# A change to a kernel

A Trainium2 kernel in raw Bass for eight cores. Each change is traced through the code before it is run; then its result is given, and at the end why.

## The inputs

From the reference program:

~~~python
D_MODEL = 1024
BATCH = 16
SEQ = 2048
DEPTH = 2
CHUNK = 64
D_PLE = 256
EPS = 1e-6
A_HEADS = 8
A_HEAD_DIM = 64
A_WIDTH = A_HEADS * A_HEAD_DIM
A_LEFT_CHUNKS = 8
A_BAND = (A_LEFT_CHUNKS + 1) * CHUNK
REL_MAX = 128
B_HEADS = 4
B_NOPE = 128
B_ROPE = 64
B_VDIM = 128
B_WIDTH = B_HEADS * B_VDIM
Q_LORA = 256
KV_LORA = 128
ROPE_THETA = 10000.0
Q_BLOCK = 128
MAX_POS_OFFSET = 4096
D_MIX = A_WIDTH + B_WIDTH
IN_SIZES = (A_WIDTH, A_WIDTH, A_WIDTH, A_WIDTH, Q_LORA, KV_LORA, B_ROPE, B_WIDTH)
D_IN = 4 * A_WIDTH + Q_LORA + KV_LORA + B_ROPE + B_WIDTH
kernel_name = "hybrid_chunked_relpos_mla_trunk"
def setup_inputs(seed: int = 0) -> dict:
    key = jax.random.key(seed)
    ks = jax.random.split(key, 20)
    f32 = jnp.float32
    nrm = lambda k, shape, fan_in: jax.random.normal(k, shape, f32) * (fan_in ** -0.5)
    gain = lambda k, shape: 1.0 + 0.05 * jax.random.normal(k, shape, f32)
    x = jax.random.normal(ks[0], (BATCH, SEQ, D_MODEL), f32)
    p = jax.random.normal(ks[1], (DEPTH, BATCH, SEQ, D_PLE), f32)
    offs = jax.random.randint(ks[2], (BATCH, 1), 0, MAX_POS_OFFSET, dtype=jnp.int32)
    positions = (jnp.arange(SEQ, dtype=jnp.int32)[None, :] + offs).astype(jnp.int32)
    return {
        "x": x,
        "p": p,
        "positions": positions,
        "norm_mix": gain(ks[3], (DEPTH, D_MODEL)),
        "w_in": nrm(ks[4], (DEPTH, D_MODEL, D_IN), D_MODEL),
        "rel_bias": 0.5 * jax.random.normal(ks[5], (DEPTH, A_HEADS, 2 * REL_MAX + 1), f32),
        "g_q": gain(ks[6], (DEPTH, Q_LORA)),
        "w_uq": nrm(ks[7], (DEPTH, Q_LORA, B_HEADS * (B_NOPE + B_ROPE)), Q_LORA),
        "g_kv": gain(ks[8], (DEPTH, KV_LORA)),
        "w_ukv": nrm(ks[9], (DEPTH, KV_LORA, B_HEADS * (B_NOPE + B_VDIM)), KV_LORA),
        "w_out": nrm(ks[10], (DEPTH, D_MIX, D_MODEL), D_MIX),
        "norm_ple": gain(ks[11], (DEPTH, D_MODEL)),
        "w_pe": nrm(ks[12], (DEPTH, D_PLE, D_MODEL), D_PLE),
        "w_pg": nrm(ks[13], (DEPTH, D_MODEL, D_MODEL), D_MODEL),
        "b_pg": 0.02 * jax.random.normal(ks[14], (DEPTH, D_MODEL), f32),
        "norm_final": gain(ks[15], (D_MODEL,)),
    }
~~~

## The kernel

This version passes the check below. Parts that the changes do not touch are left out, as marked.

~~~python
import contextlib
import numpy as np
import concourse.bass as bass
import concourse.mybir as mybir
from concourse.bass_utils import run_bass_kernel_spmd
F32 = mybir.dt.float32
BF16 = mybir.dt.bfloat16
I32 = mybir.dt.int32
AF = mybir.ActivationFunctionType
ALU = mybir.AluOpType
NCORES = 8
SEQ = 2048
# ... lines 13 to 22 left out
T_QA, T_KA, T_VA, T_GA, T_CQ, T_CKV, T_KR, T_GB = 0, 4, 8, 12, 16, 18, 19, 20
NTILE = 24
W1_ORDER = (16, 18, 20, 22, 8, 10, 4, 6, 0, 2, 12, 14)
SCORE_BANKS = (2, 3, 7)
# ... lines 27 to 31 left out
class Counts:
# ... lines 33 to 36 left out
    def up(self, name, *key):
        self.value[name] = self.value.get(name, 0) + 1
        self.when[(name,) + key] = self.value[name]
        return self.handles.get(name), 1
    def landed(self, name, *key):
        self.value[name] = self.value.get(name, 0) + 16
        self.when[(name,) + key] = self.value[name]
        return self.handles.get(name), 16
    def same(self, name, key, other):
        self.when[(name,) + key] = self.when[(name,) + other]
    def at(self, name, *key):
        return name, self.when[(name,) + key] if self.handles else 1
class NoInstruction:
    def then_inc(self, sem, n):
        return self
class Stream:
# ... lines 53 to 57 left out
    def wait_ge(self, name, value):
        if self.h is None or self.passed.get(name, 0) >= value:
            return
        self.passed[name] = value
        if self.next_wait is not None and self.next_wait[0] != name:
            self.h.wait_ge(self.counts.handles[self.next_wait[0]], self.next_wait[1])
        self.next_wait = (name, value)
# ... lines 65 to 76 left out
    def matmul(self, out, lhsT, rhs, start, stop, skip=False):
        return self.place(lambda h: h.matmul(out, lhsT=lhsT, rhs=rhs, start=start, stop=stop, skip_group_check=skip))
    def transpose(self, out, in_, ident):
        return self.place(lambda h: h.transpose(out, in_, ident))
    def act(self, out, in_, func, scale=1.0, bias=None):
        if bias is None:
            return self.place(lambda h: h.activation(out=out, in_=in_, func=func, scale=scale))
        return self.place(lambda h: h.activation(out=out, in_=in_, func=func, scale=scale, bias=bias))
    def tt(self, out, in0, in1, op):
        return self.place(lambda h: h.tensor_tensor(out=out, in0=in0, in1=in1, op=op))
# ... lines 87 to 101 left out
    def dma(self, out, in_):
        return self.place(lambda h: h.dma_start(out=out, in_=in_))
# ... lines 104 to 130 left out
class Pace:
# ... lines 132 to 137 left out
        self.ring = [0.0] * len(SCORE_BANKS)
        self.turn = 0
# ... lines 140 to 146 left out
    def on_act(self, after, us):
        self.act = max(self.act, after + self.LAG) + us
        return self.act + 0.1
    def on_dve(self, after, us):
        self.dve = max(self.dve, after + self.LAG) + us
        return self.dve + 0.1
# ... lines 153 to 157 left out
    def take_ring(self, free):
        self.ring[self.turn % len(self.ring)] = free
        self.turn += 1
# ... lines 161 to 167 left out
    def spend(self, pe, act, steps):
        for s in steps:
            kind = s[0]
            if kind == "z":
                _, l, _, tile, part = s
# ... lines 173 to 177 left out
                elif part == 1:
# ... lines 179 to 189 left out
                    elif T_KA <= tile < T_VA:
                        self.take_round(self.on_dve(self.pe, 0.7))
                    elif tile < T_KA:
                        self.take_round(max(self.on_act(self.pe, 0.6), self.on_dve(self.pe, 0.7)))
                    else:
                        self.take_round(self.on_dve(self.on_act(self.pe, 0.6), 0.7))
            elif kind in ("lsum", "xrow", "lrow", "absorb", "out"):
                self.pe = max(self.pe, self.next_round()) + {"lsum": 0.35, "absorb": 0.25, "out": 1.73}.get(kind, 0.15)
                us = {"lsum": 0.3, "absorb": 0.7, "out": 0.7}.get(kind)
                self.take_round(self.on_dve(self.pe, us) if us else self.on_act(self.pe, 0.3))
            elif kind in ("lq", "ltr", "xsum"):
                self.pe = max(self.pe, self.ring[self.turn % len(self.ring)]) + {"lq": 0.43, "ltr": 0.3, "xsum": 0.4}[kind]
                if kind == "ltr" or (kind == "lq" and s[3] % 2 == 0):
                    self.take_ring(self.on_act(self.pe, 0.6))
# ... lines 204 to 213 stand in the diff
                self.on_dve(0.0, 2.0)
            elif kind in ("xsq", "hcast"):
                self.on_act(0.0, 0.55)
            elif kind == "gsq":
                self.on_act(0.0, 0.55)
# ... lines 219 to 221 left out
    def when(self, s):
# ... lines 223 to 225 left out
        bank = self.ring[self.turn % len(self.ring)]
        return bank if s[0] == "scores" else max(bank, self.done[s])
# ... lines 228 to 299 left out
    after = [[] for _ in range(nu + 8)]
    last_a = max(k for k in range(nu) if units[k][0] == "a")
    for k, (kind, hh, j, last) in enumerate(units):
# ... lines 303 to 317 left out
def project_steps(l, n):
    def z(tile):
        act = 0.0 if tile == T_KR or T_KA <= tile < T_VA else 1.0 if l == 0 and T_CQ <= tile < T_CKV else 0.5
        return [(0.86, 0.0, [("z", l, n, tile, 0)]), (0.86, act, [("z", l, n, tile, 1)])]
    absorb = [(0.25, 0.0, [("absorb", l, kc)]) for kc in range(2)]
    one = absorb + [(0.0, 0.0, [("tables", l, 0)])] if l > 0 and n == 0 else []
    one += z(T_CQ) + z(T_CQ + 1) + z(T_CKV) + z(T_GB)
    one += [(0.3, 0.0, [("lsum", l, n)])] + z(T_GB + 1) + [(0.15, 0.2, [("lrow", l, n)] + ([("fills",)] if l == 0 and n == 0 else []))]
    one += z(T_GB + 2) + z(T_GB + 3)
# ... lines 327 to 351 stand in the diff
        if l == 0:
            more = {sums[0]: ("xsum", n + 1, 1), sums[1]: ("xsum", n + 1, 0), sums[1] + 1: ("xpow", l, n + 1), row: ("xrow", l, n + 1)}
            for c in range(4):
                more[squares[0] + c] = ("xsq", n + 1, 4 + c)
                more[squares[1] + c] = ("xsq", n + 1, c)
        else:
            more = {end - 46: ("xpow", l, n + 1), end - 43: ("xrow", l, n + 1)}
        for i, s in more.items():
            put[i] = (0.4 if s[0] == "xsum" else 0.1, 0.5 if s[0] == "xsq" else 0.2, s)
        if start:
            for k in range(12):
                steps[k + 1][2].append(("rope", 0, k) if k < 11 else ("sin", 0))
                steps[end - 32 + k][2].append(("rope", 1, k) if k < 11 else ("sin", 1))
            steps[end - 19][2].append(("bload", 0, 0))
# ... lines 366 to 436 left out
def plan():
    steps = [("begin",)] + [("xsq", 0, c) for c in range(4)] + [("xsum", 0, 0)] + [("xsq", 0, c) for c in range(4, 8)]
    steps += [("xsum", 0, 1), ("xpow", 0, 0), ("xrow", 0, 0)] + [("xout", 0, 0, c) for c in range(8)] + [("w0",)]
    for l in range(2):
        one, two = project_steps(l, 0)
        for _, _, s in one + two:
            steps += s
        for n in range(1, NG):
            ta, tb = attention_steps(l, n - 1)
            one, two = project_steps(l, n)
# ... lines 447 to 469 left out
def banks(steps):
    table = {}
    turn = [0, 0, 0, 0]
    wide = False
    def take(key, which, ring):
        table[key] = ring[turn[which] % len(ring)]
        turn[which] += 1
    for s in steps:
        kind = s[0]
        if kind == "z" and s[4] in (0, 2):
            wide = False
# ... lines 481 to 491 stand in the diff
                take(s + (1,), 0, ROUND_BANKS)
        elif kind in ("out", "gate", "grow", "frow"):
            if kind == "gate":
                wide = True
            if wide:
                take(s, 1, WIDE_BANKS)
            else:
                take(s, 0, ROUND_BANKS)
        elif kind == "emit":
            take(s, 2, EMB_BANKS)
    return table
def build_program():
    nc = bass.Bass("TRN2", target_bir_lowering=False)
    def din(name, shape, dt):
        return nc.dram_tensor(name, shape, dt, kind="ExternalInput").ap()
    def dscr(name, shape, dt):
        return nc.dram_tensor(name, shape, dt, kind="Internal").ap()
# ... lines 509 to 515 left out
    w_qr_d = din("w_qr", [2, 128, 2, 512], F32)
# ... lines 517 to 527 left out
    BANK = banks(PLAN)
    EMUL = {0: (0, 256, 128), 1: (0, 384, 0), 2: (128, 512, 0), 3: (256, 512, 0), 4: (0, 128, 256)}
    EMUL0 = {0: (0, 256, 128), 1: (128, 384, 128), 2: (256, 512, 128), 3: (384, 512, 128)}
    top = contextlib.ExitStack()
    def SB(name, shape, dt):
        return top.enter_context(nc.sbuf_tensor("sb_" + name, shape, dt))
    with top:
        PSA = top.enter_context(nc.psum_tensor("psa", [128, 8 * 512], F32))
        PS = [PSA[:, i * 512:(i + 1) * 512] for i in range(8)]
# ... lines 537 to 543 stand in the diff
        SG = SB("sg", [128, 3 * 2048], BF16)
        KA = SB("ka", [128, 4096], BF16)
        QA = SB("qa", [128, 4096], BF16)
        VA = SB("va", [128, 2, 4, 520], BF16)
        CKT = SB("ckt", [128, 5, 1024], BF16)
        CKV = SB("ckvt", [128, 20, 130], BF16)
        ONA = SB("ona", [128, 2048], BF16)
        ONB = SB("onb", [128, 2048], BF16)
        MX = SB("mx", [128, 8, 512], BF16)
        PTB = SB("pt", [128, 4096], BF16)
        SC = SB("sc", [128, 8192], BF16)
        CS = SB("cs", [128, 2, 512], F32)
        XS = SB("xs", [128, 4096], BF16)
        RB = SB("rb", [128, 2, 512], F32)
# ... lines 558 to 575 left out
        def scf(i):
            return SC[:, i * 1024:(i + 1) * 1024].bitcast(F32)
# ... lines 578 to 590 left out
        CQN = [ptv(6), ptv(7)]
# ... lines 592 to 651 left out
        STAT = {}
        turn = 0
# ... lines 654 to 660 left out
        def slab_before(l, n):
            return (l, n - 1) if n > 0 else (l - 1, NG - 1)
        C = Counts()
        def tensor_program(h):
            pe = Stream(h, C)
            free = {}
            def open_bank(bank):
                for ev in free.pop(bank, ()):
                    pe.wait_ge(*C.at(*ev))
# ... lines 670 to 689 left out
            def banded_scores(l, n, k, hh, ti, bank):
                c, half = hh // 2, hh % 2
                if k < 2:
                    if (l, n) == (0, 0):
                        pe.wait_ge(*C.at("gmem", "ckv"))
                    pe.wait_ge(*C.at("aproj", l, n, "qa", T_QA + 3))
                    pe.wait_ge(*C.at("dproj", l, n, T_QA + 3))
                tl = TILES[n][ti]
                for i, (j, q0, q1) in enumerate(tl):
                    ring = n % 2 if j >= 0 else (n + 1) % 2
                    a = ring * 2048 + c * 512 + j % 4 * 128
                    m = pe.matmul(PS[bank][:, q0 * 128:q1 * 128], KA[:, a:a + 128], qav[:, c, half, q0 * 128:q1 * 128], True, True)
                    if i == len(tl) - 1:
# ... lines 703 to 708 stand in the diff
                          True, False)
                pe.matmul(PS[bank][:, c0:SL], CKT[:, slot, 512 + jj * 128:512 + (jj + 1) * 128],
                          QB[:, q + 2048 + hh * 512 + c0:q + 2048 + (hh + 1) * 512], False, True).then_inc(*C.up("psc", l, n, k))
            def banded_values(l, n, k, hh, ti, state):
                if ti == 0:
                    state["left"] = [5 if n % NSL else q + 1 for q in range(4)]
                    open_bank(ACC_A)
                pe.wait_ge(*C.at("dmul", l, n, k))
                tl = TILES[n][ti]
                for j, q0, q1 in tl:
                    ring = n % 2 if j >= 0 else (n + 1) % 2
# ... lines 720 to 736 left out
            for s in PLAN:
                kind = s[0]
                if kind == "z":
                    _, l, n, tile, part = s
# ... lines 741 to 745 left out
                        free[bank] = [("aproj", l, n, "va", tile - T_VA)]
                    else:
                        zgroup(l, n, tile, range(part * 4, part * 4 + 4), bank)
                        free[bank] = [("dproj", l, n, tile)]
                        if T_CQ <= tile < T_CKV:
                            free[bank] = [("aproj", l, n, "cq", tile - T_CQ)]
                        elif T_QA <= tile < T_KA:
                            free[bank] = [("aproj", l, n, "qa", tile), ("dproj", l, n, tile)]
# ... lines 754 to 776 left out
                elif kind == "lsum":
# ... lines 778 to 780 left out
                    for j in range(4):
                        for i in range(2):
                            pe.wait_ge(*(C.at("dproj", l, n, "sq", i) if l > 0 else C.at("aproj", l, n, "sq", i)))
                            sq = SQ[:, i, :] if l > 0 else CQN[i]
                            pe.matmul(PS[bank][:, j:j + 1], sq[:, j * 128:(j + 1) * 128], ones_b[:, 0:1], i == 0, i == 1)
                    for j in range(4):
                        pe.wait_ge(*C.at("aproj", l, n, "sq", 2))
# ... lines 788 to 807 left out
                elif kind == "absorb":
                    _, l, kc = s
# ... lines 810 to 817 left out
                    m.then_inc(*C.up("plat", *s))
                    free[bank] = [("dproj",) + s]
                elif kind == "ltr":
# ... lines 821 to 823 left out
                    pe.wait_ge(*C.at("dproj", l, n, "ckt"))
                    for j in range(4):
                        m = pe.transpose(PSB[bank][:, j * 128:(j + 1) * 128], CKT[:, n % 5, j * 128:(j + 1) * 128], ident_b[:])
                    m.then_inc(*C.up("plat", *s))
                    free[bank] = [("aproj", l, n, "ckv")]
                elif kind == "lq":
                    _, l, n, hh = s
                    bank = BANK[s]
                    open_bank(bank)
                    pe.wait_ge(*C.at("dproj", "absorb", l, 1))
                    for kc in range(2):
                        pe.wait_ge(*C.at("dproj", l, n, "cqn", kc))
                        m = pe.matmul(PS[bank], wabs[:, kc, hh * 128:(hh + 1) * 128], CQN[kc], kc == 0, kc == 1)
                    m.then_inc(*C.up("plat", *s))
# ... lines 838 to 852 stand in the diff
                    bank = BANK[s]
                    open_bank(bank)
                    if u == "a":
                        banded_scores(l, n, k, hh, j, bank)
                    else:
                        latent_scores(l, n, k, hh, j, bank)
# ... lines 859 to 889 left out
                elif kind == "bmix":
# ... lines 891 to 894 left out
                    pe.wait_ge(*C.at("aproj", "btail", l, n, hh))
# ... lines 896 to 898 left out
                elif kind == "out":
# ... lines 900 to 903 left out
                    for kc in range(8):
                        pe.wait_ge(*C.at(f"wo{kc // 2}", l))
# ... lines 906 to 965 left out
        def scalar_program(h):
# ... lines 967 to 970 left out
            turn = 0
            def gate(l, n, tile, bank, f):
# ... lines 973 to 975 left out
                ac.act(scf(f), PS[bank], AF.Tanh, 0.5).then_inc(*C.up("aproj", l, n, "tanh", tile))
                tanh_read[f] = ("dproj", l, n, tile)
            def row_copy(s, m, bank):
# ... lines 979 to 982 left out
                ac.act(RWO[0:m, w, :], PS[bank][0:m, 0:128], AF.Copy).then_inc(*C.up("arow", *s))
                rows_sent[w] = (f"row{w}",) + s
            for s in PLAN:
# ... lines 986 to 1008 left out
                elif kind == "xrow":
                    if s == ("xrow", 0, 0):
                        ac.wait_ge(*C.at("prow", *s))
                        ac.act(RB[:, 0, :], PS[BANK[s + (0,)]], AF.Copy).then_inc(*C.up("arow", *s))
                    else:
                        row_copy(s, 4, BANK[s + (0,)])
                elif kind == "z":
                    _, l, n, tile, part = s
                    bank = BANK["z", l, n, tile]
                    if part == 0:
                        continue
                    if part == 2:
                        j = tile - T_VA
                        if n == 0:
                            ac.wait_ge(*C.at("gmem", "va", l))
                        ac.wait_ge(*C.at("pz", l, n, tile))
                        ac.act(VA[:, n % 2, j, :].rearrange("p (h d) -> p h d", d=65)[:, :, 0:64],
                               PS[bank].rearrange("p (h d) -> p h d", d=64), AF.Copy).then_inc(*C.up("aproj", l, n, "va", j))
                    elif T_QA <= tile < T_KA:
                        ac.wait_ge(*C.at("pz", l, n, tile))
                        ac.act(qav[0:64, tile - T_QA, 0, :], PS[bank][0:64, :], AF.Copy).then_inc(
# ... lines 1030 to 1035 stand in the diff
                            ac.wait_ge(*C.at("aproj", l, n, "cq", i))
                            ac.act(CQN[i], scf(2 + i), AF.Square).then_inc(*C.up("aproj", l, n, "sq", i))
                    elif tile == T_CKV:
                        ac.wait_ge(*C.at("dproj", l, n, tile))
                        ac.act(ptv(5), scf(4), AF.Square).then_inc(*C.up("aproj", l, n, "sq", 2))
                    elif tile >= T_GB or T_GA <= tile < T_CQ:
                        gate(l, n, tile, bank, turn % 2)
                        turn += 1
                elif kind == "lrow":
                    if s == ("lrow", 0, 0):
                        for g in range(2):
                            ac.wait_ge(*C.at("prow", *s, g))
                            ac.act(scf(7) if g == 0 else RB[:, 1, :], PS[BANK[s + (g,)]], AF.Copy).then_inc(*C.up("arow", *s, g))
                    else:
                        row_copy(s, 8, BANK[s + (0,)])
                elif kind == "ltr":
                    _, l, n = s
# ... lines 1053 to 1058 stand in the diff
                        for k in range(4):
                            ac.wait_ge(*C.at(f"rope1_{k}", 2))
                    ac.wait_ge(*C.at("plat", *s))
                    a = n % 2 * 4096 + hh * 512
                    ac.act(QB[:, a:a + 512], PS[BANK[s]], AF.Copy).then_inc(*C.up("aproj", l, n, "qb", hh))
                elif kind == "scores":
# ... lines 1065 to 1073 left out
                elif kind == "btail":
                    o = s[3] % 2
                    ac.wait_ge(*C.at("ptail", *s))
                    ac.act(ONB[:, 1024 + o * 512:1024 + (o + 1) * 512], PSB[BANK[s]][:, 0:512], AF.Copy).then_inc(*C.up("aproj", *s))
                elif kind == "hcast":
                    _, l, n, c = s
                    ac.wait_ge(*C.at("dwide", "out", l, n, c))
                    ac.act(hb2(n % 2, c), hch(HBUF[l][n], c), AF.Copy, gple[:, l, c:c + 1]).then_inc(*C.up("awide", *s))
# ... lines 1082 to 1100 left out
                elif kind == "frow":
# ... lines 1102 to 1104 left out
                    ac.act(RB[:, 1, :], PS[BANK[s]], AF.Copy).then_inc(*C.up("arow", *s))
        def vector_program(h):
            dv = Stream(h, C)
            rows_landed = {}
            def rope_angle(i, k):
# ... lines 1110 to 1115 left out
                if k == 0:
                    dv.wait_ge(*(C.at("dpar") if i == 0 else C.at("arope", 0)))
                    dv.wait_ge(*C.at(f"pos{i}", i))
                    dv.ts(a0, pos, invf[:, 0:1], ALU.mult).then_inc(*C.up("drope", i, k))
                elif k == 1:
                    dv.ts(ki, a0, float(1 / (2 * np.pi)), ALU.mult).then_inc(*C.up("drope", i, k))
                elif k == 2:
                    dv.stt(a0, ki, -TWO_PI_HI, a0, ALU.mult, ALU.add).then_inc(*C.up("drope", i, k))
                elif k == 3:
                    dv.stt(a0, ki, -TWO_PI_LO, a0, ALU.mult, ALU.add).then_inc(*C.up("drope", i, k))
                elif k == 4:
                    dv.ts(kf, a0, PI, ALU.is_gt, -2 * PI, ALU.mult).then_inc(*C.up("drope", i, k))
                elif k == 6:
                    dv.ts(kf, a0, -PI, ALU.is_lt, 2 * PI, ALU.mult).then_inc(*C.up("drope", i, k))
                elif k == 8:
                    dv.ts(a1, a0, PI / 2, ALU.add).then_inc(*C.up("drope", i, k))
                elif k == 9:
                    dv.ts(kf, a1, PI, ALU.is_gt, -2 * PI, ALU.mult).then_inc(*C.up("drope", i, k))
                elif k == 10:
                    dv.tt(a1, a1, kf, ALU.add).then_inc(*C.up("drope", i, k))
# ... lines 1136 to 1151 left out
                dv.wait_ge(*C.at("aproj", l, n, "tanh", tile))
                dv.stt(out, scf(f), 1.0, PS[bank], ALU.add, ALU.mult).then_inc(*C.up("dproj", l, n, tile))
# ... lines 1154 to 1167 left out
            turn = 0
            for at, s in enumerate(PLAN):
# ... lines 1170 to 1204 left out
                elif kind == "xout":
# ... lines 1206 to 1213 left out
                    dv.stt(hbv(n % 2, c), xstage(l, n, c), gmix[:, l, c:c + 1], rb, ALU.mult, ALU.mult).then_inc(*C.up("dnorm", l, n, c))
                elif kind == "z":
                    _, l, n, tile, part = s
# ... lines 1217 to 1219 left out
                    if T_CQ <= tile < T_CKV:
                        if l > 0:
                            i = tile - T_CQ
                            dv.wait_ge(*C.at("aproj", l, n, "cq", i))
                            dv.tt(SQ[:, i, :], scf(2 + i), scf(2 + i), ALU.mult).then_inc(*C.up("dproj", l, n, "sq", i))
                    elif tile == T_CKV:
                        dv.wait_ge(*C.at("pz", l, n, tile))
                        dv.copy(scf(4), PS[bank]).then_inc(*C.up("dproj", l, n, tile))
                    elif tile == T_KR:
                        if (l, n) != (0, 0):
                            dv.wait_ge(*C.at("dproj", *slab_before(l, n), "qr", 1, 1))
                        dv.wait_ge(*C.at("cs0", l, n))
                        dv.wait_ge(*C.at("pz", l, n, tile))
                        dv.tt(scf(5)[0:64, :], PS[bank][0:64, :], CS[0:64, 0, :], ALU.mult).then_inc(*C.up("dproj", l, n, "kr", 0))
                        dv.wait_ge(*C.at("cs1", l, n))
                        dv.tt(scf(6)[0:64, :], PS[bank][64:128, :], CS[64:128, 1, :], ALU.mult).then_inc(*C.up("dproj", l, n, tile))
                    elif T_KA <= tile < T_VA:
# ... lines 1237 to 1243 left out
                        dv.copy(KA[:, a:a + 512], PS[bank]).then_inc(*C.up("dproj", l, n, tile))
                    elif tile < T_KA:
# ... lines 1246 to 1248 left out
                        dv.copy(qav[64:128, tile, 1, :], PS[bank][64:128, :]).then_inc(*C.up("dproj", l, n, tile))
# ... lines 1250 to 1252 left out
                elif kind == "lsum":
# ... lines 1254 to 1256 left out
                    dv.ts(rcs[:, k, 0:4], src[:, 0:4], 1.0 / 256, ALU.mult, EPS, ALU.add).then_inc(*C.up("dstat", *s, 0))
                    dv.ts(rcs[:, k, 4:8], src[:, 4:8], 1.0 / 128, ALU.mult, EPS, ALU.add).then_inc(*C.up("dstat", *s))
                elif kind == "lnorm":
# ... lines 1260 to 1262 left out
                    for i in range(2):
                        dv.wait_ge(*(C.at("arow", *r, 0) if first else C.at(f"in{ROW[r][0]}_0", *r)))
                        dv.stt(CQN[i], scf(2 + i), gq[:, l, i:i + 1], scf(7), ALU.mult, ALU.mult).then_inc(*C.up("dproj", l, n, "cqn", i))
                    dv.wait_ge(*C.at("dproj", l, n, T_CKV))
                    dv.wait_ge(*(C.at("arow", *r, 1) if first else C.at(f"in{ROW[r][0]}_1", *r)))
                    dv.stt(CKT[:, n % 5, 0:512], scf(4), gkv[:, l, 0:1], RB[:, 1, :], ALU.mult, ALU.mult).then_inc(
                        *C.up("dproj", l, n, "ckt"))
                elif kind == "absorb":
                    dv.wait_ge(*C.at("plat", *s))
                    dv.copy(wabs[:, s[2], :], PS[BANK[s]]).then_inc(*C.up("dproj", *s))
                elif kind == "krt":
                    _, l, n, h0 = s
                    dv.wait_ge(*C.at("dproj", l, n, T_KR))
                    dv.tt(CKT[h0:h0 + 64, n % 5, 512:1024], scf(5)[0:64, :], scf(6)[0:64, :], ALU.add).then_inc(
                        *C.up("dproj", l, n, "krt", h0))
                elif kind == "lq" and s[3] % 2 == 1:
                    _, l, n, hh = s
                    a = n % 2 * 4096 + hh * 512
                    if (l, n) == (0, 1):
                        for k in range(4):
# ... lines 1283 to 1294 stand in the diff
                        if n < 2:
                            dv.wait_ge(*C.at("gmem", "qb", l, n))
                        dv.tt(QB[h0:h0 + 64, a:a + 512], scf(5)[h0:h0 + 64, :], scf(6)[h0:h0 + 64, :], ALU.add).then_inc(
                            *C.up("dproj", l, n, "qr", pp, k2))
                elif kind == "scores":
                    if UNITS[s[2]][s[3]][0] == "a":
# ... lines 1301 to 1304 left out
                elif kind == "values":
# ... lines 1306 to 1308 left out
                    if u == "a" and last:
# ... lines 1310 to 1314 left out
                        dv.tt(ONA[:, :].rearrange("p (q d) -> p q d", d=512)[:, :, hh * 64:(hh + 1) * 64], ov[:, :, 0:64],
                              bc_last(r, 64), ALU.mult).then_inc(*C.up("dacc", l, n, "a", hh))
                    elif u == "b" and j in (4 * t + 1, 4 * t + 3):
# ... lines 1318 to 1327 left out
                        dv.tt(ONB[:, a:a + 256].rearrange("p (q d) -> p q d", d=128), ov[:, :, 0:128], bc_last(r, 128),
                              ALU.mult).then_inc(*C.up("dacc", l, n, "b", hh, g))
                    while unmasked:
                        mask(*unmasked.pop(0)[1:])
                elif kind == "atail":
                    _, l, n, c = s
                    if (l, n) != (0, 0):
                        dv.wait_ge(*C.at(f"mx{c}", *slab_before(l, n)))
# ... lines 1336 to 1338 left out
                    dv.stt(MX[:, c, :], PSB[BANK[s]][:, 0:512], 0.5, SG[:, c * 512:(c + 1) * 512], ALU.mult, ALU.mult).then_inc(
                        *C.up("dmix", l, n, c))
                elif kind == "bmix":
                    _, l, n, hh = s
                    a = (1 + n % 2) * 2048 + hh * 512
                    if (l, n) != (0, 0):
                        dv.wait_ge(*C.at(f"mx{4 + hh}", *slab_before(l, n)))
                    dv.wait_ge(*C.at("ptail", *s))
                    dv.stt(MX[:, 4 + hh, :], PS[BANK[s]], 0.5, SG[:, a:a + 512], ALU.mult, ALU.mult).then_inc(*C.up("dmix", l, n, 4 + hh))
                elif kind == "out":
# ... lines 1349 to 1352 left out
                    dv.tt(hch(b, c), PS[BANK[s]], hch(b, c), ALU.add).then_inc(*C.up("dwide", *s))
                elif kind == "gstat":
                    _, l, n = s
                    dv.wait_ge(*C.at("psum", "gsum", l, n, 7))
                    dv.ts(rcs[:, STAT[s], 0:4], PS[6 if n == 0 else 7][:, 0:4], 1.0 / DM, ALU.mult, EPS, ALU.add).then_inc(
                        *C.up("dstat", *s))
                elif kind == "gate":
# ... lines 1360 to 1363 left out
                    dv.tt(utf(c % 2), PS[BANK[s]], rbp(n % 2), ALU.mult).then_inc(*C.up("dwide", *s))
                elif kind == "emit":
# ... lines 1366 to 1369 left out
                    dv.stt(utf(2 + c % 2), utf(c % 2), 1.0, PS[BANK[s]], ALU.add, ALU.mult).then_inc(*C.up("dwide", *s))
                    dv.wait_ge(*C.at("dwide", *s))
                    dv.stt(hch(b, c), utf(2 + c % 2), 0.5, hch(b, c), ALU.mult, ALU.add).then_inc(*C.up("dwide", "h", l, n, c))
                elif kind == "fstat":
                    _, l, n = s
                    dv.wait_ge(*C.at("psum", "fsum", l, n, 7))
                    to = rs1[:, n, :] if l == 0 else rcs[:, STAT[s], 0:4]
                    dv.ts(to, PS[6][:, 0:4], 1.0 / DM, ALU.mult, EPS, ALU.add).then_inc(*C.up("dstat", *s))
                elif kind == "final":
# ... lines 1379 to 1382 left out
                    dv.stt(hc, hc, gfin[:, c:c + 1], RB[:, 1, :], ALU.mult, ALU.mult).then_inc(*C.up("dwide", *s))
        def pool_program(h):
# ... lines 1385 to 1389 left out
            def pow_rows(s, src, ready):
# ... lines 1391 to 1395 left out
                po.tt(RWC[:, w, 0:src.shape[1]], src, nhalf[:, 0:src.shape[1]], ALU.pow).then_inc(*C.up("gpow", *s))
                before[0] = C.at("gpow", *s)
                rows_used[w] = s
            def input_weights(l, tiles):
                for a in tiles:
# ... lines 1401 to 1407 left out
                            po.wait_ge(*C.at("pwide", "out", 0, 1, 7))
                    po.dma(W1[:, a:a + 2, :], w_in_d[l, :, a:a + 2, :]).then_inc(*C.landed("w1_%d" % (a // 2), l))
            def second_slab(c):
                po.dma(xstage(0, 1, c), x_d[0, 1, :, c, :]).then_inc(*C.landed(xstage_sem(0, 1, c), "sq", 0, 1, c))
                C.same(xstage_sem(0, 1, c), ("use", 0, 1, c), ("sq", 0, 1, c))
            def latent_weights(l):
# ... lines 1414 to 1420 stand in the diff
                kind = s[0]
                if kind == "begin":
                    alone()
                    po.fill(ident_f[:], 1.0).then_inc(*C.up("gmem", "i0"))
                    before[0] = C.at("gmem", "i0")
# ... lines 1426 to 1441 left out
                elif kind == "w0":
# ... lines 1443 to 1449 left out
                    po.dma(wuv[:], w_uv_d[0]).then_inc(*C.landed("wuv", 0))
                elif kind == "xpow":
                    _, l, n = s
                    if (l, n) == (0, 0):
                        r = rcs[:, STAT["xsum", 0, 0], 0:4]
                        po.wait_ge(*C.at("dstat", "xsum", 0, 1))
                        alone()
                        po.tt(r, r, nhalf[:, 0:4], ALU.pow).then_inc(*C.up("gpow", "xrow", 0, 0))
# ... lines 1458 to 1462 left out
                elif kind == "fills":
                    for i in range(2):
                        alone()
                        po.fill(VA[:, i, :, :], 1.0).then_inc(*C.up("gmem", "va", 0))
# ... lines 1467 to 1482 left out
                elif kind == "lsum":
                    _, l, n = s
                    if (l, n) == (0, 0):
# ... lines 1486 to 1488 left out
                        po.tt(r, r, nhalf[:, :], ALU.pow).then_inc(*C.up("gpow", "lrow", 0, 0))
# ... lines 1490 to 1511 left out
                elif kind == "w2":
                    _, l, part = s
# ... lines 1514 to 1532 left out
                elif kind == "w1":
# ... lines 1534 to 1538 left out
                    else:
                        po.dma(wuv[:], w_uv_d[1]).then_inc(*C.landed("wuv", 1))
                elif kind == "pads":
# ... lines 1542 to 1559 left out
                    for i in range(2):
                        alone()
                        po.fill(VA[:, i, :, :], 1.0).then_inc(*C.up("gmem", "va", 1))
                        before[0] = C.at("gmem", "va", 1)
        def sync_program(h):
# ... lines 1565 to 1567 left out
            def load_x(l, n, c, use):
# ... lines 1569 to 1571 left out
                sp.dma(xstage(l, n, c), src).then_inc(*C.landed(xstage_sem(l, n, c), use, l, n, c))
            def send_row(s, m, outs):
# ... lines 1574 to 1578 left out
                sp.dma(rows_d[i * 8:i * 8 + m, :], RWO[0:m, w, :]).then_inc(*C.landed(f"row{w}", *s))
                sp.wait_ge(*C.at(f"row{w}", *s))
                for k, out in enumerate(outs):
                    sp.dma(out, spread_rows(i, k)).then_inc(*C.landed(f"in{w}_{k}", *s))
                row_turn[i] = ((w, s), len(outs))
            for s in PLAN:
                kind = s[0]
                if kind == "begin":
                    sp.dma(par[:], par_d).then_inc(*C.landed("par", 0))
                    for k in range(4):
# ... lines 1589 to 1591 left out
                        d.then_inc(*C.landed(f"x0_{k}", "sq", 0, 0, c))
# ... lines 1593 to 1595 left out
                    sp.dma(MXf[:, 0:1024].bitcast(I32),
                           bass.AP(pos_d.tensor, pos_d[0, 0:1].offset, [[SL, 4], [0, 32], [1, SL]])).then_inc(*C.landed("pos0", 0))
                    sp.dma(PTB[:, 1024:2048].bitcast(I32),
                           bass.AP(pos_d.tensor, pos_d[1, 0:1].offset, [[SL, 4], [0, 32], [1, SL]])).then_inc(*C.landed("pos1", 1))
                elif kind == "sin" and s[1] == 0:
                    sp.wait_ge(*C.at("drope", 0, "neg"))
                    tab, neg = ONB[0:32, :].bitcast(F32), MXf[0:32, 3072:4096].bitcast(F32)
                    for q in range(4):
                        sp.dma(CS[q * 32:(q + 1) * 32, 0, :], tab[:, 512:1024]).then_inc(*C.landed("cs0", 0, 0))
                    for q in range(4):
                        sp.dma(CS[q * 32:(q + 1) * 32, 1, :], neg if q % 2 == 0 else tab[:, 0:512]).then_inc(*C.landed("cs1", 0, 0))
                elif kind == "ropeout":
                    i = s[1]
                    tab = (ONB[:, :] if i == 0 else QB[:, 4096:6144]).bitcast(F32)
                    neg = (MXf[:, 3072:4096] if i == 0 else KA[:, 2048:3072]).bitcast(F32)
                    sp.wait_ge(*C.at("drope", i, "neg"))
                    for k in range(4):
# ... lines 1613 to 1618 stand in the diff
                        sp.wait_ge(*C.at("dproj", l, n - 1, "turn", 1, 1))
                    elif l > 0:
                        sp.wait_ge(*C.at("plat", "absorb", 1, 1))
                    sp.wait_ge(*C.at(f"rope{n // 4}_{n % 4}", 2))
                    sp.dma(CS[:, 0, :], bass.AP(rope_d.tensor, rope_d[n, 0:1, 0:1].offset, [[0, 4], [SL, 32], [1, SL]])).then_inc(
                        *C.landed("cs0", l, n))
                    sp.dma(CS[:, 1, :], bass.AP(rope_d.tensor, rope_d[n, 32:33, 0:1].offset, [[0, 2], [SL, 64], [1, SL]])).then_inc(
                        *C.landed("cs1", l, n))
                elif kind == "bload":
# ... lines 1628 to 1632 left out
                    sp.dma(SG[:, 4096:6144].bitcast(F32), extb_d[l].rearrange("p h c -> p (h c)")[:, g * 1024:(g + 1) * 1024]).then_inc(
# ... lines 1634 to 1667 left out
                elif kind in ("atail", "bmix"):
# ... lines 1669 to 1672 left out
                    sp.dma(mix_d[n, :, c, :], MX[:, c, :]).then_inc(*C.landed(f"mx{c}", l, n))
                elif kind == "mload":
# ... lines 1675 to 1685 left out
                    sp.dma(mxall(b), mix_d[n].rearrange("p c t -> p (c t)")).then_inc(*C.landed(f"mi{b}", l, n))
# ... lines 1687 to 1726 left out
        C.value = {}
# ... lines 1728 to 1746 left out
def _host_inputs(x, p, positions, norm_mix, w_in, rel_bias, g_q, w_uq, g_kv, w_ukv, w_out,
# ... lines 1748 to 1761 left out
    qr = uq[:, :, :, 128:192]
# ... lines 1763 to 1796 left out
~~~

## The check

Each version is built for the chip and then run in the instruction-level simulator with its race detector on. The run must end, and the outputs must be finite and agree with the reference within bounds. A version can fail by a data race, a semaphore race, a deadlock, NaN or inf, wrong values, a read of memory that it has not written, or a refusal by the build. The simulator fills memory that was never written with NaN and refuses most reads of bytes that still belong to an earlier tile.

## Change 1, to the kernel above

~~~diff
--- before.py
+++ after.py
@@ -204,10 +204,10 @@
                 else:
                     self.take_ring(self.on_dve(self.pe, 0.7 if kind == "lq" else 0.2))
             elif kind == "lr":
-                for _ in range(2):
-                    self.pe = max(self.pe, self.ring[self.turn % len(self.ring)]) + 0.43
-                    self.take_ring(self.on_dve(self.pe, 0.7))
-                self.on_dve(self.dve, 1.2)
+                self.pe = max(self.pe, self.ring[self.turn % len(self.ring)]) + 0.43
+                self.take_ring(self.on_act(self.pe, 0.6))
+            elif kind == "lturn":
+                self.on_dve(0.0, 1.3)
             elif kind in ("krt", "xout"):
                 self.on_dve(0.0, 0.65)
             elif kind == "lnorm":
@@ -327,25 +327,26 @@
     start = l == 0 and n == 0
     one += absorb if start else z(T_KR)
     lq = [[(0.43, 0.5 * (1 - hh % 2), [("lq", l, n, hh)])] for hh in range(4)]
-    lr = [[(0.86, 0.0, [("lr", l, n, pp)])] for pp in range(2)]
+    lr = [[(0.43, 0.6, [("lr", l, n, pp)])] for pp in range(2)]
     free = lambda *s: [(0.0, 0.0, list(s))]
+    lturn = [[free(("lturn", l, n, pp, i)) for i in range(2)] for pp in range(2)]
     krt = [free(("krt", l, n, 64 * i)) for i in range(2)]
     va = [[(1.73, 0.5, [("z", l, n, T_VA + j, 2)])] for j in range(4)]
     k, q, g = ([z(a + c) for c in range(4)] for a in (T_KA, T_QA, T_GA))
     ltr = [(0.3, 0.5, [("ltr", l, n)])]
     norm, tables = free(("lnorm", l, n)), free(("tables", l, n + 1)) if n < NG - 1 else []
     if start:
-        two = va[0] + va[1] + norm + va[2] + va[3] + k[0] + ltr + k[1] + lq[0] + lq[1] + k[2] + lq[2] + lq[3] + z(T_KR) + krt[0] + krt[1]
-        two += k[3] + lr[0] + q[0] + q[1] + lr[1] + q[2] + q[3] + g[0] + g[1] + g[2] + g[3]
+        two = va[0] + va[1] + norm + va[2] + va[3] + k[0] + ltr + k[1] + lq[0] + lr[0] + lr[1] + k[2] + lq[1] + lq[2] + z(T_KR) + krt[0] + krt[1]
+        two += lq[3] + k[3] + lturn[0][0] + q[0] + lturn[0][1] + q[1] + lturn[1][0] + q[2] + lturn[1][1] + q[3] + g[0] + g[1] + g[2] + g[3]
     else:
         two = va[0] + krt[0] + va[1] + krt[1] + norm + va[2] + va[3]
-        two += k[0] + ltr + k[1] + lq[0] + lq[1] + k[2] + lq[2] + lq[3] + k[3] + lr[0] + q[0] + q[1] + lr[1] + tables + q[2] + q[3]
-        two += g[0] + g[1] + g[2] + g[3]
+        two += k[0] + ltr + k[1] + lq[0] + lr[0] + lr[1] + k[2] + lq[1] + lq[2] + k[3] + lturn[0][0] + lq[3] + q[0]
+        two += lturn[0][1] + q[1] + lturn[1][0] + q[2] + lturn[1][1] + q[3] + g[0] + tables + g[1] + g[2] + g[3]
     steps, cut = one + two, len(one)
     if n + 1 < NG:
         end = len(steps)
         if start:
-            squares, sums, row, out = (end - 35, end - 26), (end - 30, end - 21), end - 18, (end - 13, end - 9)
+            squares, sums, row, out = (end - 37, end - 26), (end - 30, end - 21), end - 18, (end - 13, end - 9)
         else:
             squares, sums, row, out = (end - 56, end - 46), (end - 50, end - 40), end - 36, (end - 26, end - 10)
         put = {out[c // 4] + c % 4: (0.0, 0.0, ("xout", l, n + 1, c)) for c in range(8)}
@@ -481,11 +482,8 @@
             take(("z",) + s[1:4], 0, ROUND_BANKS)
         elif kind in ("lsum", "absorb"):
             take(s, 0, ROUND_BANKS)
-        elif kind in ("scores", "atail", "btail", "bmix", "lq", "ltr", "xsum"):
+        elif kind in ("scores", "atail", "btail", "bmix", "lq", "lr", "ltr", "xsum"):
             take(s, 3, SCORE_BANKS)
-        elif kind == "lr":
-            take(s + (0,), 3, SCORE_BANKS)
-            take(s + (1,), 3, SCORE_BANKS)
         elif kind in ("xrow", "lrow"):
             take(s + (0,), 0, ROUND_BANKS)
             if s[:3] == ("lrow", 0, 0):
@@ -537,7 +535,7 @@
         PSB = [PSA[:, i * 512:(i + 1) * 512].bitcast(BF16) for i in range(8)]
         W1 = SB("w1", [128, NTILE, 1024], BF16)
         wabs = SB("wabs", [128, 2, 512], BF16)
-        wqr = SB("wqr", [128, 2, 512], BF16)
+        wqr = SB("wqr", [128, 2, 256], BF16)
         wuv = SB("wuv", [128, 512], BF16)
         HB = SB("hb", [128, 2 * 4096], BF16)
         QB = SB("qb", [128, 2 * 4096], BF16)
@@ -703,6 +701,7 @@
                         m.then_inc(*C.up("psc", l, n, k))
             def latent_scores(l, n, k, hh, j, bank):
                 t, b = n % NSL, n % 2
+                pe.wait_ge(*C.at("dproj", l, n, "qr", 1, 1))
                 c0 = max(0, j - 4 * t) * 128
                 slot, jj, q = (n - t + j // 4) % 5, j % 4, b * 4096
                 pe.matmul(PS[bank][:, c0:SL], CKT[:, slot, jj * 128:(jj + 1) * 128], QB[:, q + hh * 512 + c0:q + (hh + 1) * 512],
@@ -838,15 +837,13 @@
                     free[bank] = [("aproj", l, n, "qb", hh) if hh % 2 == 0 else ("dproj", l, n, "qb", hh)]
                 elif kind == "lr":
                     _, l, n, pp = s
+                    bank = BANK[s]
+                    open_bank(bank)
                     pe.wait_ge(*C.at("wqr", l))
-                    for k2 in range(2):
-                        bank = BANK[s + (k2,)]
-                        open_bank(bank)
-                        a = k2 * 256 + pp * 128
-                        for kc in range(2):
-                            m = pe.matmul(PS[bank], wqr[:, kc, a:a + 128], CQN[kc], kc == 0, kc == 1)
-                        m.then_inc(*C.up("plat", *s, k2))
-                        free[bank] = [("dproj", l, n, "turn", pp, k2)]
+                    for kc in range(2):
+                        m = pe.matmul(PS[bank], wqr[:, kc, pp * 128:(pp + 1) * 128], CQN[kc], kc == 0, kc == 1)
+                    m.then_inc(*C.up("plat", *s))
+                    free[bank] = [("aproj", l, n, "straight", pp)]
                 elif kind == "scores":
                     _, l, n, k = s
                     u, hh, j, _ = UNITS[n][k]
@@ -1030,6 +1027,8 @@
                             *C.up("aproj", l, n, "qa", tile))
                     elif T_CQ <= tile < T_CKV:
                         i = tile - T_CQ
+                        if (l, n) != (0, 0):
+                            ac.wait_ge(*C.at("dproj", *slab_before(l, n), "turn", 1, 1))
                         ac.wait_ge(*C.at("pz", l, n, tile))
                         ac.act(scf(2 + i), PS[bank], AF.Copy).then_inc(*C.up("aproj", l, n, "cq", i))
                         if l == 0:
@@ -1053,6 +1052,11 @@
                     ac.wait_ge(*C.at("plat", *s))
                     ac.act(CKV[:, n % 5 * 4:n % 5 * 4 + 4, 0:128], PSB[BANK[s]][:, 0:512].rearrange("p (j d) -> p j d", d=128),
                            AF.Copy).then_inc(*C.up("aproj", l, n, "ckv"))
+                elif kind == "lr":
+                    _, l, n, pp = s
+                    ac.wait_ge(*C.at("dproj", l, n, "ckt"))
+                    ac.wait_ge(*C.at("plat", *s))
+                    ac.act(scf(2 + pp), PS[BANK[s]], AF.Copy).then_inc(*C.up("aproj", l, n, "straight", pp))
                 elif kind == "lq" and s[3] % 2 == 0:
                     _, l, n, hh = s
                     if (l, n) == (0, 1):
@@ -1283,12 +1287,15 @@
                             dv.wait_ge(*C.at(f"rope1_{k}", 2))
                     dv.wait_ge(*C.at("plat", *s))
                     dv.copy(QB[:, a:a + 512], PS[BANK[s]]).then_inc(*C.up("dproj", l, n, "qb", hh))
-                elif kind == "lr":
-                    _, l, n, pp = s
-                    dv.wait_ge(*(C.at("dproj", l, n, "krt", 64) if pp == 0 else C.at("dproj", l, n, "qr", 0, 1)))
-                    for k2 in range(2):
-                        dv.wait_ge(*C.at("plat", *s, k2))
-                        dv.tt(scf(5 + k2), PS[BANK[s + (k2,)]], CS[:, k2, :], ALU.mult).then_inc(*C.up("dproj", l, n, "turn", pp, k2))
+                elif kind == "lturn":
+                    _, l, n, pp, part = s
+                    if part == 0:
+                        dv.wait_ge(*(C.at("dproj", l, n, "krt", 64) if pp == 0 else C.at("dproj", l, n, "qr", 0, 1)))
+                        dv.wait_ge(*C.at("aproj", l, n, "straight", pp))
+                        dv.tt(scf(5), scf(2 + pp), CS[:, 0, :], ALU.mult).then_inc(*C.up("dproj", l, n, "turn", pp, 0))
+                        dv.wait_ge(*C.at(f"swap{pp}", l, n, 3))
+                        dv.tt(scf(6), scf(4 + 3 * pp), CS[:, 1, :], ALU.mult).then_inc(*C.up("dproj", l, n, "turn", pp, 1))
+                        continue
                     dv.wait_ge(*C.at("dproj", l, n, "turn", pp, 1))
                     for k2 in range(2):
                         h0, a = k2 * 64, n % 2 * 4096 + 2048 + (2 * pp + k2) * 512
@@ -1414,7 +1421,7 @@
                 uq, uk = absorb_src(l)
                 po.dma(uq, w_qn_d[l].rearrange("p h d -> p (h d)")).then_inc(*C.landed("uq", l))
                 po.dma(uk, w_uk_d[l].rearrange("p h d -> p (h d)")).then_inc(*C.landed("uk", l))
-                po.dma(wqr[:, :, :], w_qr_d[l]).then_inc(*C.landed("wqr", l))
+                po.dma(wqr[:, :, :], w_qr_d[l, :, :, 0:256]).then_inc(*C.landed("wqr", l))
             rows_used = [None, None]
             masked = 0
             for s in PLAN:
@@ -1613,6 +1620,12 @@
                         p = slice(k * 32, (k + 1) * 32)
                         for r, src in ((0, tab[p, 512:1024]), (1, neg[p, :]), (2, tab[p, 0:512])):
                             sp.dma(rope_d[i * 4 + k, r * 32:(r + 1) * 32, :], src).then_inc(*C.landed(f"rope{i}_{k}", r))
+                elif kind == "lr":
+                    _, l, n, pp = s
+                    sp.wait_ge(*C.at("aproj", l, n, "straight", pp))
+                    for k in range(4):
+                        to, of = k * 32, (k ^ 1) * 32
+                        sp.dma(scf(4 + 3 * pp)[to:to + 32, :], scf(2 + pp)[of:of + 32, :]).then_inc(*C.landed(f"swap{pp}", l, n, k))
                 elif kind == "tables":
                     _, l, n = s
                     if n > 0:
~~~

### Trace

1. The diff in order:
   - Pace: `lr` becomes one ring turn plus an ACT cost; `lturn` is a DVE cost.
   - `project_steps`: `lr` moves to just after `lq[0]`, four `lturn` steps are added, `tables` moves after `lturn[1][1]`, and start's `squares` goes from end-35 to end-37.
   - `banks`: one score bank per `lr`.
   - `wqr` shrinks from [128,2,512] to [128,2,256].
   - `latent_scores` waits on "qr",1,1.
   - PE `lr`: one group of two matmuls, freed by "straight".
   - ACT: the cq copy waits on the previous slab's "turn",1,1; a new copy goes from PSUM to scf(2+pp).
   - DVE `lturn`: part 0 multiplies, part 1 adds.
   - Pool: the `wqr` load takes columns 0:256.
   - SP: four 32-partition SBUF copies from scf(2+pp) to scf(4+3*pp), on semaphores swap0 and swap1.

2. Does the host's second half of `w_qr` equal a plain block swap? The old column was `k2 * 256 + pp * 128`, where k2=0 was multiplied by CS[:,0] and k2=1 by CS[:,1]. CS[:,1] carries the signs: `neg if q % 2 == 0 else tab[:, 0:512]`, so −sin on blocks 0 and 2, +sin on 1 and 3. The rotated operand must therefore be an unsigned swap of 32-row blocks. `(k ^ 1) * 32` gives 0←32, 32←0, 64←96, 96←64. Each pp holds two heads of 64 rows, and h0 = k2*64 writes head 2*pp+k2. The values match by the tables' structure; the host lines themselves are left out.

3. Slices: wqr columns 0:256 cover pp*128 for pp = 0 and 1. The load casts F32 to BF16 on the Pool queue; the Trainium skill's page on DMA allows a cast only there. Both `lr` readers stay below 256, so they are in bounds.

4. PE `lr` reads CQN without its own cqn wait. In both orders `lq[0]` comes immediately before it on PE and waits on cqn 0 and 1. The last reader of CQN is now `lq[3]`, which stands earlier than the old `lr[1]` after q[1], so the lifetime of ptv(6) and ptv(7) does not grow.

5. Score bank: ACT reads it, `free[bank] = [("aproj", l, n, "straight", pp)]`, and the next `open_bank` on it waits for that. `take(s, 3, SCORE_BANKS)` gives key ("lr",l,n,pp), which PE and ACT both use. Closed.

6. Does ACT overwrite scf(2+pp) while cq is still needed? It waits on "ckt". DVE raises cqn 0, cqn 1, then ckt on the one dproj count, and the l=1 squares come earlier. At l=0 the Squares are ACT's own earlier instructions, and PE's lsum, which the chain to ckt goes through, waits on them. Closed by `ac.wait_ge(*C.at("dproj", l, n, "ckt"))`.

7. Does SP overwrite live data? pp=0 targets scf(4): its readers are the ckt product on DVE and ACT's Square into ptv(5). pp=1 targets scf(7): its readers are the cqn products, and its writers are the ACT row copy on slab (0,0) or the in-row DMA, whose completion DVE waited on before cqn. SP waits on straight, which follows ckt and the Square on ACT. All are ordered.

8. DVE part 0, pp=0: it waits krt 64 (last reader of scf 5 and 6), then straight 0, and writes scf(5). It then waits swap0 key 3 and writes scf(6). At slab index 0 that value is 64, at index 3 it is 256, at the eighth slab 512. All four DMAs must land for it, and the next slab's increments come only after a later straight. The Trainium skill's DMA page warns of counts mixed by DMAs in flight sharing a semaphore; here the wait is for the total of all issued, so no partial count satisfies it. pp=1 waits qr 0,1 first. Part 1 waits turn pp,1 for its scf operands. Operands are all SBUF fp32 starting at partition 0 in part 0.

9. Next slab's writers. ACT's cq copy to scf(2) and scf(3) waits on the earlier turn 1,1, which follows both swap waits and both multiplies. DVE's T_CKV copy to scf(4) comes after DVE's own wait on "turn",0,1 in part 1, which covers the turn reading it. The row chain therefore inherits the order.

10. CS reuse: `lturn` reads CS after T_KR on the same engine has waited cs0 and cs1. The reload for n+1 waits "turn",1,1 of n. Could SP block at `tables` before issuing `lr` copies? In the ordinary order `lr` precedes `tables` by many steps. For start, `tables` is not in `two`; its placement is left out. For layer 1 slab 0, the reload waits on plat absorb; the attention of slab (0,3) has waited T_QA+3, which follows lturn[1][1] in DVE order, provided it precedes absorb in the partly hidden plan.

11. Deadlock test on a middle slab: SP at `lr` waits ACT straight, which waits PE `lr` and DVE ckt; both stand earlier in PLAN. DVE's turn waits SP copies from an earlier step, and ACT's new cq wait points at the previous slab. Every edge goes backward. In start, `lr` sits at end-33 and end-32, after `norm` at end-42, and T_KR at end-27 precedes lturn at end-20. No cycle is visible.

12. Attention readiness: `lq[3]` moved, yet it precedes q[0] or k[3]; qr 1,1 precedes q[3], so the T_QA+3 wait still covers qr and dproj qb. The even qb copies precede the qa copies on ACT. The explicit qr wait in `latent_scores` only adds strength.

13. Put indices in start: `two` has 44 steps. Squares stand at end-37 to end-34 before the sum at end-30; then end-26 to end-23 before end-21; xpow end-20; xrow end-18; xout from end-13. The order holds. In other slabs the four added steps shift everything later: for l=1 and n >= 1, xpow goes from 11 to 15 and xrow from 14 to 18, still after lrow at 11. The `continue` in part 0 skips only the tail of its own branch, as no code after the chain is printed.

14. Weighing: the riskiest new access is the swap1 DMA into scf(7), shared with the row broadcast; it is closed by straight on one side and by the turn 1,1 wait before cq on the other. Hidden users of SC remain unseen. The forecast is a pass.

Verdict before the run: it passes the check (chance of passing: 77 in 100).

### Result

The version passed the check. It also gave the right result on a Trainium2 chip.

## Why change 1 passed

A near version failed with a semaphore race:

~~~text
SemaphoreRace: DVE (I-17499) waits for semaphore $170 s_swap >= 64, which can be met by SP (I-21467) (incremented it to 16), SP (I-21468) (incremented it to 32), SP (I-21469) (incremented it to 48), SP (I-21470) (incremented it to 64) and also by SP (I-21471) (incremented it to 80), SP (I-21472) (incremented it to 96), SP (I-21473) (incremented it to 112), SP (I-21474) (incremented it to 128): on hardware the wait may pass after either.
~~~

From that version to this one:

~~~diff
--- before.py
+++ after.py
@@ -1294,5 +1294,5 @@
                         dv.wait_ge(*C.at("aproj", l, n, "straight", pp))
                         dv.tt(scf(5), scf(2 + pp), CS[:, 0, :], ALU.mult).then_inc(*C.up("dproj", l, n, "turn", pp, 0))
-                        dv.wait_ge(*C.at("swap", l, n, pp, 3))
+                        dv.wait_ge(*C.at(f"swap{pp}", l, n, 3))
                         dv.tt(scf(6), scf(4 + 3 * pp), CS[:, 1, :], ALU.mult).then_inc(*C.up("dproj", l, n, "turn", pp, 1))
                         continue
@@ -1626,5 +1626,5 @@
                     for k in range(4):
                         to, of = k * 32, (k ^ 1) * 32
-                        sp.dma(scf(4 + 3 * pp)[to:to + 32, :], scf(2 + pp)[of:of + 32, :]).then_inc(*C.landed("swap", l, n, pp, k))
+                        sp.dma(scf(4 + 3 * pp)[to:to + 32, :], scf(2 + pp)[of:of + 32, :]).then_inc(*C.landed(f"swap{pp}", l, n, k))
                 elif kind == "tables":
                     _, l, n = s
~~~

The change could most easily break at the wait before the second `lturn` product. `lr` 0 and `lr` 1 are adjacent in the step list and both precede `lturn`. SP's copies for `pp` 1 wait only on `C.at("aproj", l, n, "straight", pp)`, and the ACT copy behind that waits for `ckt` and `plat`. Nothing holds them until DVE has passed its `pp` 0 wait or until the `pp` 0 copies have landed, so eight copies can be in flight.

With one name, `swap`, the first four copies count to 64 and the next four to 128. The message shows this: DVE (I-17499) waits for 64, and SP (I-21467) to (I-21470) or (I-21471) to (I-21474) can meet it; the counts 16 to 128 are the first eight on that semaphore, so these are the `pp` 0 and `pp` 1 copies of slab (0,0). The Trainium skill's DMA page gives the rule: DMAs in flight sharing a semaphore can fill the count before the earlier one has landed.

`C.landed(f"swap{pp}", l, n, k)` and the matching wait give each `pp` its own semaphore. The same `pp` cannot overlap across slabs: ACT's cq copy waits for the previous slab's `"turn", 1, 1`, which DVE reaches after both swap waits, and the next `straight` follows that copy on ACT. The near version on a chip: not run.

The trace in hindsight. The forecast was right. Step 8 decided it: the wait is for all increments issued on that semaphore, 64 on the first slab, and step 9 supplies the chain through `"turn", 1, 1` to the next slab. Step 8 did not test the two `pp` groups against each other; it relied on the names swap0 and swap1 listed in step 1.

Step 10 is false in "the attention of slab (0,3)": `rope_d[i * 4 + k` with `i` 0 and 1 gives eight slabs, so the last before layer 1 is (0,7). Step 11 is false in "both stand earlier in PLAN": `ckt` does, but the PE `lr` is the same step as the ACT copy and SP's copies. That edge closes no cycle, because PE waits there only for its bank and for `wqr`.

Steps 2, 10 and 14 left host lines, the hidden plan and other users of SC open; the pass settles them for the run inputs.

To carry over. When copies for two groups are issued ahead of the wait for the first group, check that the groups count on separate semaphores, that the wait is for the total of both groups, or that the second group's copies are ordered after the first group's have landed, and that a later use of each semaphore is ordered after its last wait or after the increments that this wait counted.
